# A change to a kernel

A Trainium2 kernel in Tile. Each change is traced through the code before it is run; then its result is given, and at the end why.

## The inputs

From the reference program:

~~~python
D_MODEL = 1024
BATCH = 1
SEQ = 2048
DEPTH = 1
GLA_HEADS = 4
GLA_VAL_WIDTH = D_MODEL // 2
GLA_DV = GLA_VAL_WIDTH // GLA_HEADS
GLA_DK = GLA_DV // 2
GLA_KEY_WIDTH = GLA_HEADS * GLA_DK
GLA_GATE_RANK = 16
GLA_TAU = 16.0
GLA_CHUNK = 64
ATT_WIDTH = D_MODEL - GLA_VAL_WIDTH
ATT_HEAD_DIM = 64
ATT_HEADS = ATT_WIDTH // ATT_HEAD_DIM
ROT_DIM = ATT_HEAD_DIM // 4
ROPE_THETA = 500000.0
DILATED_PATTERNS = ((128, 1), (512, 4), (2048, 16))
MIX_WIDTH = GLA_VAL_WIDTH + ATT_WIDTH
IN_WIDTH = 2 * GLA_KEY_WIDTH + 2 * GLA_VAL_WIDTH + 2 * GLA_GATE_RANK + 3 * ATT_WIDTH
MOE_GROUPS = 4
MOE_EXPERTS_PER_GROUP = 8
MOE_N_EXPERTS = MOE_GROUPS * MOE_EXPERTS_PER_GROUP
MOE_TOP_K = 2
MOE_D_FF = D_MODEL // 2
MOE_BLOCK = 128
EPS = 1e-6
NEG_INF = -1e30
kernel_name = 'hybrid_gla_dilated_attn_hier_moe'
_drawn_inputs = setup_inputs
def setup_inputs(seed: int = 0) -> dict:
    key = jax.random.key(seed)
    ks = jax.random.split(key, 18)
    def nrm(k, shape, scale):
        return jax.random.normal(k, shape, jnp.float32) * scale
    return {
        'x': nrm(ks[0], (BATCH, SEQ, D_MODEL), 1.0),
        'norm1_w': 1.0 + nrm(ks[1], (DEPTH, D_MODEL), 0.02),
        'w_in': nrm(ks[2], (DEPTH, D_MODEL, IN_WIDTH), D_MODEL ** -0.5),
        'gla_fwd_gate_w': nrm(ks[3], (DEPTH, GLA_GATE_RANK, GLA_KEY_WIDTH), GLA_GATE_RANK ** -0.5),
        'gla_fwd_gate_b': nrm(ks[4], (DEPTH, GLA_KEY_WIDTH), 0.1),
        'gla_bwd_gate_w': nrm(ks[5], (DEPTH, GLA_GATE_RANK, GLA_KEY_WIDTH), GLA_GATE_RANK ** -0.5),
        'gla_bwd_gate_b': nrm(ks[6], (DEPTH, GLA_KEY_WIDTH), 0.1),
        'gla_norm_w': 1.0 + nrm(ks[7], (DEPTH, GLA_DV), 0.02),
        'w_out': nrm(ks[8], (DEPTH, MIX_WIDTH, D_MODEL), MIX_WIDTH ** -0.5),
        'norm2_w': 1.0 + nrm(ks[9], (DEPTH, D_MODEL), 0.02),
        'router_group_w': nrm(ks[10], (DEPTH, D_MODEL, MOE_GROUPS), D_MODEL ** -0.5),
        'router_group_b': nrm(ks[11], (DEPTH, MOE_GROUPS), 0.01),
        'router_expert_w': nrm(ks[12], (DEPTH, MOE_GROUPS, D_MODEL, MOE_EXPERTS_PER_GROUP), D_MODEL ** -0.5),
        'router_expert_b': nrm(ks[13], (DEPTH, MOE_GROUPS, MOE_EXPERTS_PER_GROUP), 0.01),
        'expert_w_gate': nrm(ks[14], (DEPTH, MOE_N_EXPERTS, D_MODEL, MOE_D_FF), D_MODEL ** -0.5),
        'expert_w_up': nrm(ks[15], (DEPTH, MOE_N_EXPERTS, D_MODEL, MOE_D_FF), D_MODEL ** -0.5),
        'expert_w_down': nrm(ks[16], (DEPTH, MOE_N_EXPERTS, MOE_D_FF, D_MODEL), MOE_D_FF ** -0.5),
        'final_norm_w': 1.0 + nrm(ks[17], (D_MODEL,), 0.02),
    }
def setup_inputs(seed=0):
    import zlib
    import numpy as np
    out = dict(_drawn_inputs(seed))
    spreads = {}
    factors = {'router_group_b': 4.781, 'router_expert_b': 3.526, 'final_norm_w': 2.877}
    for name, (base, spread) in spreads.items():
        noise = np.random.default_rng([zlib.crc32(name.encode()), seed]).standard_normal(out[name].shape)
        drawn = base * np.exp(spread * noise) if base else spread * noise
        out[name] = __import__('jax').numpy.asarray(drawn.astype(out[name].dtype))
    for name, factor in factors.items():
        out[name] = (out[name] * factor).astype(out[name].dtype)
    return out
~~~

## The kernel

This version passes the check below. Parts that the changes do not touch are left out, as marked.

~~~python
import math
from contextlib import ExitStack
from itertools import zip_longest
import numpy as np
import concourse.bass as bass
import concourse.tile as tile
from concourse import mybir
from concourse.bass import ds
from concourse.masks import make_identity
from concourse._compat import with_exitstack
F32 = mybir.dt.float32
F32R = mybir.dt.float32r
BF16 = mybir.dt.bfloat16
I32 = mybir.dt.int32
# ... lines 15 to 17 left out
ALU = mybir.AluOpType
AX = mybir.AxisListType
PSUM = bass.MemoryType.PSUM
DRAM = bass.MemoryType.DRAM
P = 128
S = 2048
D = 1024
KD = D // P
NQ = 4
TQ = S // NQ
EPS = 1e-6
NEG = -1e30
NE = 32
NWIDE = 16
# ... lines 32 to 38 stand in the diff
ATT_LAG = 4
LEAD = 3
NFIX = 1
CUTS = 2
FRONT = 4
YSB = 3
# ... lines 45 to 51 stand in the diff
EARLY_LOW = {1: 14, 2: 15, 3: 15}
NRAW, NSPL, CRAW = 8, 4, 6
PPB = 5
PSS, PSO, PSG = 4, 1, 2
C_GQ, C_GK, C_GV, C_GG, C_LR = 0, 256, 512, 1024, 1536
C_AQ, C_AK, C_AV = 1568, 2080, 2592
def f32(ap):
    return ap.bitcast(F32)
def host_constants():
    t = np.arange(S, dtype=np.float32)
    inv = np.float32(500000.0) ** (-(np.arange(0, 16, 2, dtype=np.float32) / np.float32(16)))
    ang = t[:, None] * inv.astype(np.float32)[None, :]
    cos, sin = np.cos(ang).T.astype(np.float32), np.sin(ang).T.astype(np.float32)
    one, zero = np.ones((48, S), np.float32), np.zeros((48, S), np.float32)
    ropec = np.tile(np.concatenate([cos, cos, one], 0), (2, 1))
# ... lines 67 to 75 left out
def tile_trunk(ctx, tc, x, norm1_w, w_in, gfw, gfb, gbw, gbb, gnw, w_out, norm2_w, rgw, rgb, rew, reb,
               ewg, ewu, ewd, fnw, ropec, ropes, amask, out):
    nc = tc.nc
    V, A, G, T, SY = nc.vector, nc.scalar, nc.gpsimd, nc.tensor, nc.sync
# ... lines 80 to 82 left out
    uS = [scratch("uhi", (NQ - 2, P, KD * TQ)), scratch("ulo", (NQ - 2, P, KD * TQ))]
    qS = scratch("q", (8, 130, S))
    khS, klS = scratch("khi", (8, 64, S)), scratch("klo", (8, 64, S))
    vS = scratch("v", (S, 512))
    gvS = scratch("gv", (S, 512))
    ggS = scratch("gg", (S, 512))
    gqS = scratch("gq", (256, S))
    gkS = scratch("gk", (256, S))
    lrS = scratch("lr", (96, S))
    lseS = scratch("lse", (3, 8, S))
    attS = scratch("att", (512, S))
    glaS = scratch("gla", (S, 512))
    hS = scratch("h", (S, D))
    uS2 = scratch("u2", (S, D))
    xS = scratch("xlist", (2, NE))
    cp = ctx.enter_context(tc.tile_pool(name="cp", bufs=1, reuse_waits="tile"))
    ident = cp.tile([P, P], F32, name="ident")
    make_identity(nc, ident)
    mhalf = cp.tile([P, 16], F32, name="mhalf")
    V.memset(mhalf, -0.5)
    xr = x[0]
    by_class = lambda t: t.rearrange("(l c) n -> c l n", c=16)
    def row_bcast(w, n):
        return bass.AP(tensor=w.tensor, offset=w.offset, ap=[[0, P], [1, n]])
# ... lines 107 to 111 left out
    def split(dst_hi, dst_lo, src, low=None):
        A.copy(dst_hi, src)
        (low or V).tensor_tensor(dst_lo, src, f32(dst_hi), op=ALU.subtract)
    def w_stat(pm, u, w, m0, m, cuts=1):
        ps = pm.tile([P, 512], F32, name="psm")
        (uh, ul), (wh, wl) = u, w
        for c in range(cuts):
            ts = slice(512 // cuts * c, 512 // cuts * (c + 1))
            for k in range(KD):
                T.matmul(ps[:m, ts], wh[:, k, m0:m0 + m], uh[:, k, ts], start=(k == 0), stop=False)
                T.matmul(ps[:m, ts], wh[:, k, m0:m0 + m], ul[:, k, ts], start=False, stop=False)
                T.matmul(ps[:m, ts], wl[:, k, m0:m0 + m], uh[:, k, ts], start=False, stop=(k == KD - 1))
        return ps
    def x_stat(pm, u, w, i, n):
        ps = pm.tile([P, 512], F32, name="psm")
        (uh, ul), (wh, wl) = u, w
        sl = slice(i * P, (i + 1) * P)
        for k in range(KD):
            T.matmul(ps[:, :n], uh[:, k, sl], wh[:, k, :n], start=(k == 0), stop=False)
            T.matmul(ps[:, :n], uh[:, k, sl], wl[:, k, :n], start=False, stop=False)
            T.matmul(ps[:, :n], ul[:, k, sl], wh[:, k, :n], start=False, stop=(k == KD - 1))
# ... lines 133 to 135 left out
    def block(p, b):
        if p == 2:
            return (lambda t: t[:, b::16]), (lambda t: duo(t, b)), am[:, 768:896], 0
        st, c, j, nj = (1, 0, b, 16) if p == 0 else (4, *divmod(b, 4), 4)
# ... lines 140 to 143 left out
    def joint_lse(half, pS, tiles):
        hs = slice(4 * half, 4 * half + 4)
# ... lines 146 to 149 left out
        V.tensor_tensor(V_l, V_l, mine(nm), op=ALU.subtract)
        ps = pS.tile([P, 512], F32, name="psS")
# ... lines 152 to 157 left out
        yield
# ... lines 159 to 164 left out
        yield
# ... lines 166 to 172 left out
        V.tensor_tensor(R, R, M[:, None, :].to_broadcast([64, 3, P]), op=ALU.subtract)
# ... lines 174 to 176 left out
        yield
        A.activation(Z, Z, AF.Ln)
        V.tensor_tensor(Z, Z, M, op=ALU.add)
# ... lines 180 to 183 left out
        yield
    with ExitStack() as ca:
# ... lines 186 to 189 left out
        def load_w(pool, c0, n, low=None):
            wh = pool.tile([P, KD, pool_w[pool]], F32R, name="wh")[:, :, :n]
            wl = pool.tile([P, KD, pool_w[pool]], F32R, name="wl")[:, :, :n]
# ... lines 193 to 197 left out
        with ExitStack() as c1:
# ... lines 199 to 204 left out
            U, XT, POW = {}, {}, {}
# ... lines 206 to 247 left out
                ct = [ev.tile([P, 512], F32, name=n) for n in ("cs", "sn")]
# ... lines 249 to 257 left out
            for i in range(4):
# ... lines 259 to 262 left out
                nxt = norm_tile(0, i + 1) if i < 3 else None
                turn_tile(0, i, xs)
                xs = nxt
            for q in range(NQ):
                cs, sn = rope_load(q)
# ... lines 268 to 334 left out
        with ExitStack() as c2:
            wp = c2.enter_context(tc.tile_pool(name="wp", bufs=2, reuse_waits="tile"))
# ... lines 337 to 399 left out
            def maxima(h):
                aq, kk = MX.pop(h)
                for p in range(3):
                    for b0 in range(0, 16, 2):
# ... lines 404 to 406 left out
                        for i in range(2):
                            qa, ka, _, _ = block(p, b0 + i)
# ... lines 409 to 414 left out
                        for i in range(2):
# ... lines 416 to 422 left out
                            V.tensor_tensor_reduce(st[:, :n], o, ma, scale=-0.125, scalar=3e38, op0=ALU.add, op1=ALU.min,
                                                   accum_out=nm[:, col:col + 1])
                            je = sp.tile([P, 256], BF16, name="je", bufs=2)
                            A.activation(je[:, :n], st[:, :n], AF.Exp, bias=nm[:, col:col + 1], scale=-1.0,
                                         accum_out=zt[:, col:col + 1])
# ... lines 428 to 444 left out
            nxt = load_w(wp, *jobs[0][1:3])
            for n, (q, c0, nc_, dst, d0) in enumerate(jobs):
# ... lines 447 to 455 left out
                if n + 1 < len(jobs):
                    nxt = load_w(wp, *jobs[n + 1][1:3])
# ... lines 458 to 472 left out
    with ExitStack() as cb:
# ... lines 474 to 510 left out
        ATT, VAL, OUTS = {}, {}, {}
# ... lines 512 to 521 left out
        def att_scores(h, p, blocks):
# ... lines 523 to 536 left out
            for e, b in enumerate(blocks):
                ks, qs, _, _ = block(p, b)
# ... lines 539 to 546 left out
        def att_values(h, p, blocks, pts):
# ... lines 548 to 555 left out
            for e, b in enumerate(blocks):
# ... lines 557 to 560 left out
                cs = lambda k: slice(None) if p == 0 else slice(b // 4, 4 * k, 4)
# ... lines 562 to 573 left out
        def att_out(h):
            po, _ = OUTS.pop(h)
# ... lines 576 to 643 left out
        def gla_prep(g):
# ... lines 645 to 648 left out
            for i4 in range(4):
                sl = quarters()[i4]
# ... lines 651 to 665 left out
        def gla_scan(g):
# ... lines 667 to 673 left out
            for n8 in range(0, 31, GC):
# ... lines 675 to 687 left out
                yield
            GD[g] = qd, ki, v, ss
        def gla_out(g):
            qd, ki, v, ss = GD.pop(g)
            cols = slice(128 * g, 128 * g + 128)
            def scores(i4):
                sc = psG.tile([P, 8, 64], F32, name="psg")
                for n in range(8):
                    nn = 8 * i4 + n
                    for r in (slice(0, 64), slice(64, 128)):
# ... lines 698 to 701 left out
            def values(i4, at):
# ... lines 703 to 713 left out
                A.copy(oe, po)
# ... lines 715 to 721 left out
            def gated(oe, sg):
                vr = gs.tile([P, 4], F32, name="vr")
                o2 = gs.tile([P, P], F32, name="o2", bufs=1)
                for i in range(4):
                    A.activation(o2, oe[:, i], AF.Square, accum_out=vr[:, i:i + 1])
                V.tensor_scalar(vr, vr, 1.0 / P, EPS, op0=ALU.mult, op1=ALU.add)
                G.tensor_tensor(vr, vr, mhalf[:, 0:4], op=ALU.pow)
# ... lines 729 to 733 left out
            yield
            done = None
            for i4 in range(4):
                sg = gate_load(i4)
                nxt = scores(i4 + 1) if i4 < 3 else None
                yield
                oe = values(i4, as_)
                as_ = nxt
                if done:
                    A.dma_start(*done)
                yield
# ... lines 745 to 747 left out
                yield
            A.dma_start(*done)
        def both(a, b):
            live = [a, b]
            while live:
                for x in list(live):
                    try:
                        next(x)
                        yield
                    except StopIteration:
                        live.remove(x)
        def gla_ready(g):
            if g < 4:
                if g:
                    yield from gla_decay(g, psG)
                yield from gla_prep(g)
        def all_gla():
# ... lines 765 to 767 left out
            for _ in range(GLA_WAIT):
                yield
            yield from gla_ready(0)
            for g in range(4):
                yield from gla_scan(g)
                if g < 3:
                    gla_load(g + 1)
                yield from both(gla_out(g), gla_ready(g + 1))
# ... lines 776 to 782 left out
        for n, _ in enumerate(attention()):
            if n in (2, 8, 14, 20):
                next(work3, None)
            cred += GLA_RATE
            while cred >= 1:
                next(work2, None)
                cred -= 1
        for _ in work2:
            pass
    cg.close()
    dp = ctx.enter_context(tc.tile_pool(name="dp", bufs=1, side="right", reuse_waits="tile"))
    iota32 = dp.tile([P, NE], F32, name="iota32")
    G.iota(iota32, pattern=[[1, NE]], base=0, channel_multiplier=0, allow_small_or_imprecise_dtypes=True)
    iotar = dp.tile([P, ROWS], F32, name="iotar")
    G.iota(iotar, pattern=[[1, ROWS]], base=0, channel_multiplier=0, allow_small_or_imprecise_dtypes=True)
    tok1 = dp.tile([P, 16], F32, name="tok1")
    G.iota(tok1, pattern=[[P, 16]], base=1, channel_multiplier=1, allow_small_or_imprecise_dtypes=True)
    eid = dp.tile([P, 32], F32, name="eid")
    pos = dp.tile([P, 32], F32, name="pos")
    cw = dp.tile([P, 32], F32, name="cw")
    cnt = dp.tile([P, NE], F32, name="cnt")
    key = dp.tile([P, NE], F32, name="key")
    order = dp.tile([1, NE], U32, name="order")
    idx = dp.tile([P, NE + NGRP], I32, name="idx")
    ids = dp.tile([P, NE], I32, name="ids")
    wtab = dp.tile([P, NE], F32, name="wtab")
    idso = dp.tile([CAPX, NWIDE], I32, name="idso")
# ... lines 810 to 816 stand in the diff
    seq = [0] + narrow[:FRONT]
    del narrow[:FRONT]
    close = [w for w in reversed(wide[:-1]) if (w + 1) % 4][:len(wide) - len(narrow)]
    for w in wide:
        seq.append(w)
        if w not in close:
            seq.append(narrow.pop(0))
    seq += range(NE - NLAST, NE)
    todo = []
    for n, r in enumerate(seq):
        todo += [("up", r, 0), ("up", r, 1)]
        if n:
            todo += [("dn", seq[n - 1], 0), ("dn", seq[n - 1], 1)]
        todo += [("up", r, 2), ("up", r, 3)]
    todo += [("dn", seq[-1], 0), ("dn", seq[-1], 1)]
    rw = ctx.enter_context(tc.tile_pool(name="rw", bufs=1, side="right", reuse_waits="tile"))
    RAW, CH, DL, regs, used = {}, {}, {}, {}, set()
    spool = {}
    def raw_slot(n, dt=F32):
        return (rw if n < CRAW else spool["wk"]).tile([P, 4, 512], dt, name=f"raw{n}")
    def split_slots(n):
        return [(spool["wk"] if n else rw).tile([P, 4, 512], F32R, name=f"{w}{n}") for w in ("whi", "wlo")]
    def raw_load(i):
        kind, r, c = todo[i]
        if r >= NFIX and r not in regs:
            regs[r] = SY.value_load(order[0:1, r:r + 1], min_val=0, max_val=NE - 1)
        part = lambda w: w[0][ds(regs[r], 1) if r >= NFIX else slice(r, r + 1)].rearrange("o (c k p) f -> p (o c) k f", p=P, k=2)[:, c]
        raw = RAW[i] = raw_slot(i % NRAW)
        if kind == "up":
            one = SY.dma_start(raw[:, 0:2], part(ewg))
            DL[i] = SY.dma_start(raw[:, 2:4], part(ewu)).ins
        else:
            one = SY.dma_start(raw.rearrange("p (k n) f -> p k (n f)", k=2), part(ewd))
            DL[i] = one.ins
        if i >= NRAW:
            tc.add_manual_dep(one.ins, DL[i - (LQ if i > NRAW + LEAD or i < NRAW + 2 else LQ0)].name, mybir.DependencyInfo(mybir.DependencyClass.Sync, mybir.DependencyReason.DATA))
    def done(i):
        used.add(i)
        while len(RAW) < len(todo) and len(RAW) - NRAW in used:
            raw_load(len(RAW))
    def parts(i, high, low=None):
        raw = RAW[i]
        hi, lo = split_slots(i % NSPL)
        (A.copy if high is A else high.tensor_copy)(hi, raw)
        CH[todo[i]] = hi, lo, [f32(hi), f32(lo)] if todo[i][1] == seq[0] else [raw]
        def lower():
            low.tensor_tensor(lo, raw, f32(hi), op=ALU.subtract)
            if todo[i][1] >= NWIDE or todo[i][1] == seq[0]:
                done(i)
        return lower
    with ExitStack() as cc:
        wo = cc.enter_context(tc.tile_pool(name="wo", bufs=1, reuse_waits="tile"))
        mp = cc.enter_context(tc.tile_pool(name="mp", bufs=2, reuse_waits="tile"))
        rs_ = cc.enter_context(tc.tile_pool(name="rs", bufs=2, reuse_waits="tile"))
        pco = cc.enter_context(tc.tile_pool(name="pco", bufs=4, space=PSUM, reuse_waits="tile"))
        pct = cc.enter_context(tc.tile_pool(name="pct", bufs=2, space=PSUM, reuse_waits="tile"))
        pcr = cc.enter_context(tc.tile_pool(name="pcr", bufs=2, space=PSUM, reuse_waits="tile"))
        n2b = wo.tile([P, D], F32, name="n2b")
        A.dma_start(n2b, row_bcast(norm2_w, D))
        wr = wo.tile([P, KD, 64], F32, name="wr")
# ... lines 877 to 883 left out
        A.dma_start(rb[:, 0:4], row_bcast(rgb, 4))
        A.dma_start(rb[:, 4:36], row_bcast(reb, 32))
        upper = wo.tile([P, P], BF16, name="upper")
        V.memset(upper, 1.0)
        G.affine_select(out=upper, in_=upper, pattern=[[1, P]], compare_op=ALU.is_gt, fill=0.0, base=0,
                        channel_multiplier=-1)
# ... lines 890 to 895 left out
        eint = wo.tile([P, 1], I32, name="eint")
        G.iota(eint, pattern=[[0, 1]], base=0, channel_multiplier=1)
        kint = wo.tile([P, 1], I32, name="kint")
        V.tensor_scalar(kint, eint, 5, 1, op0=ALU.arith_shift_right, op1=ALU.bitwise_and)
        V.tensor_scalar(eint, eint, 31, None, op0=ALU.bitwise_and)
# ... lines 901 to 905 left out
        V.tensor_scalar(first, ecol, float(NFIX), 2e6, op0=ALU.is_lt, op1=ALU.mult)
        V.tensor_tensor(first, first, ecol, op=ALU.subtract)
# ... lines 908 to 916 left out
        C = {}
        def mix_load(i):
            t0 = i * P
            at = mp.tile([P, 4, P], F32, name="at")
            gl = mp.tile([P, 512], F32, name="gl")
            SY.dma_start(gl, by_class(glaS)[i])
            (SY if i > 1 else A).dma_start(at, attS[:, t0:t0 + P].rearrange("(j p) t -> p j t", p=P))
            xt = mp.tile([P, D], F32, name="xt2")
            C["x"] = SY.dma_start(xt, by_class(xr)[i]).ins
            mh = mp.tile([P, KD, P], F32R, name="mh")
            ml = mp.tile([P, KD, P], F32R, name="ml")
# ... lines 928 to 933 left out
        def mix_out(i):
            t0 = i * P
            xt, mh, ml = C.pop(i)
            po = [pco.tile([P, 512], F32, name="po") for _ in range(2)]
            for k in range(KD):
# ... lines 939 to 942 left out
                for n in range(2):
                    T.matmul(po[n], ml[:, k], WO[k][:, 0, 512 * n:512 * n + 512], start=False, stop=(k == KD - 1))
            h = mp.tile([P, D], F32, name="h", bufs=1)
            for n in range(2):
                V.tensor_tensor(h[:, 512 * n:512 * n + 512], po[n], xt[:, 512 * n:512 * n + 512], op=ALU.add)
            SY.dma_start(hS[t0:t0 + P, :], h)
            u2 = mp.tile([P, D], F32, name="u2")
            junk = mp.tile([P, D], BF16, name="junk", bufs=1)
            sq = rs_.tile([P, 1], F32, name="sq", bufs=4)
            for n in range(2):
                sl = slice(512 * n, 512 * n + 512)
                V.tensor_tensor(u2[:, sl], h[:, sl], n2b[:, sl], op=ALU.mult)
            A.activation(junk, h, AF.Square, accum_out=sq)
            V.tensor_scalar(sq, sq, 1.0 / D, EPS, op0=ALU.mult, op1=ALU.add)
            C["pow", i] = G.tensor_tensor(sq, sq, mhalf[:, 0:1], op=ALU.pow).ins
            C[i] = u2, sq
        def route_in(i):
            u2, sq = C.pop(i)
            uT = mp.tile([P, KD, P], F32, name="uT", bufs=1)
            for hf in range(2):
# ... lines 963 to 966 left out
                (A.copy if hf else V.tensor_copy)(uT[:, 4 * hf:4 * hf + 4], ps)
            A.activation(u2, u2, AF.Copy, scale=sq)
            SY.dma_start(uS2[i * P:i * P + P, :], u2)
            C[i] = uT, sq
        def route(i):
            uT, sq = C.pop(i)
            pr = pcr.tile([P, 512], F32, name="pr")
            for k in range(KD):
                T.matmul(pr[64 * (k % 2):64 * (k % 2) + 64, P:2 * P], wr[:, k], uT[:, k], start=(k < 2), stop=(k >= KD - 2),
                         skip_group_check=True)
            lt = rs_.tile([P, P], F32, name="lt")
            A.copy(lt, pr[:, P:2 * P])
            T.matmul(pr[:, 0:36], lt, pick, start=True, stop=True, skip_group_check=True)
            V.scalar_tensor_tensor(lg[:, i, 0:4], pr[:, 0:4], sq, rb[:, 0:4], op0=ALU.mult, op1=ALU.add)
            V.scalar_tensor_tensor(lg[:, i, 8:40], pr[:, 4:36], sq, rb[:, 4:36], op0=ALU.mult, op1=ALU.add)
# ... lines 982 to 1001 left out
            A.activation(ge, lg[:, i, 0:4], AF.Exp, bias=ngm, accum_out=gz)
            td = rs_.tile([P, 1], F32, name="td")
            V.tensor_tensor(td, tmx[:, i, 1:2], tmx[:, i, 0:1], op=ALU.subtract)
            C["exp", i] = A.activation(td, td, AF.Exp).ins
# ... lines 1006 to 1009 left out
            for kk in range(2):
                a_ = 2 * i + kk
                V.tensor_scalar(oh[:, a_], iota32, tf[:, kk:kk + 1], None, op0=ALU.is_equal)
                V.tensor_tensor(ohsum[:, a_ + 1], ohsum[:, a_], oh[:, a_], op=ALU.add)
                V.tensor_scalar(va[:, kk, 0], iota32, tf[:, kk:kk + 1], tok1[:, i:i + 1], op0=ALU.is_equal, op1=ALU.mult)
                V.tensor_scalar(va[:, kk, 1], iota32, tf[:, kk:kk + 1], cw[:, a_:a_ + 1], op0=ALU.is_equal, op1=ALU.mult)
            C[i] = va
        def place(i):
            pk = pcr.tile([P, 512], F32, name="pr")
            ohr = rs_.tile([P, 2, ROWS], F32, name="ohr")
            two = slice(2 * i, 2 * i + 2)
            T.matmul(pk[:, 0:64], ones, ohsum[:, two].rearrange("p a e -> p (a e)"), start=True, stop=False)
            T.matmul(pk[:, 0:64], upper, oh[:, two].rearrange("p a e -> p (a e)"), start=False, stop=True)
            for kk in range(2):
                a_ = 2 * i + kk
                jk = rs_.tile([P, NE], F32, name="jk")
                V.scalar_tensor_tensor(jk, pk[:, 32 * kk:32 * kk + 32], 1.0, oh[:, a_], op0=ALU.mult, op1=ALU.mult,
                                       accum_out=pos[:, a_:a_ + 1])
                V.tensor_scalar(ohr[:, kk], iotar, pos[:, a_:a_ + 1], None, op0=ALU.is_equal)
            C[i] = C[i], ohr
        def tabulate(i):
            va, ohr = C.pop(i)
# ... lines 1032 to 1036 left out
        def ranks():
# ... lines 1038 to 1042 left out
            V.scalar_tensor_tensor(kcol, pc[:, 32:33], 32.0, ecol, op0=ALU.mult, op1=ALU.subtract)
            V.scalar_tensor_tensor(key, pc[:, 0:NE], 32.0, iota32, op0=ALU.mult, op1=ALU.subtract)
# ... lines 1045 to 1047 left out
            A.copy(cnt, pc[:, 0:NE])
            jr = rs_.tile([P, NE], F32, name="jr")
            rcol = rs_.tile([P, 1], F32, name="rcol")
            V.scalar_tensor_tensor(jr, key, kcol, onef, op0=ALU.is_gt, op1=ALU.mult, accum_out=rcol)
            for e in range(2):
                V.tensor_scalar(perm[e], iota32, rcol, kind[:, e:e + 1], op0=ALU.is_equal, op1=ALU.mult)
# ... lines 1054 to 1070 left out
        pi = pcr.tile([P, 512], F32, name="pr")
        pw = pct.tile([P, 4, P], F32, name="pst2").rearrange("p a n -> p (a n)")
        for e, ps in ((0, pi), (1, pw)):
            T.matmul(ps[:, 0:NE], tabs[:, 0:P], perm[e], start=True, stop=True)
            T.matmul(ps[0:CAPX, NE:NE + NWIDE], tabs[:, P:ROWS], perm[e][:, 0:NWIDE], start=True, stop=True)
        V.tensor_scalar(idx[:, 0:NE], pi[:, 0:NE], -1.0, 0.0, op0=ALU.add, op1=ALU.max)
        io = rs_.tile([CAPX, NWIDE], F32, name="io")
        V.tensor_scalar(io, pi[0:CAPX, NE:NE + NWIDE], -1.0, 0.0, op0=ALU.add, op1=ALU.max)
        for e in range(P // CAPX):
            V.tensor_copy(idx[CAPX * e:CAPX * e + CAPX, NE:NE + NGRP],
                          io.rearrange("p (g e) -> p e g", e=P // CAPX)[:, e])
        def past(dst, src, base):
            none = rs_.tile([P, NE], F32, name="none")
            none = none[0:dst.shape[0], 0:dst.shape[1]]
            V.tensor_scalar(none, src, 0.0, float(NOROW), op0=ALU.is_equal, op1=ALU.mult)
            V.tensor_tensor(dst, none, base, op=ALU.add)
        past(ids, pi[:, 0:NE], idx[:, 0:NE])
# ... lines 1088 to 1095 stand in the diff
        wk = ce.enter_context(tc.tile_pool(name="wk", bufs=1, reuse_waits="tile"))
        spool["wk"] = wk
        xq = ce.enter_context(tc.tile_pool(name="xq", bufs=2, reuse_waits="tile"))
        hq = ce.enter_context(tc.tile_pool(name="hq", bufs=2, reuse_waits="tile"))
        pg = ce.enter_context(tc.tile_pool(name="pg", bufs=6, space=PSUM, reuse_waits="tile"))
        po_ = ce.enter_context(tc.tile_pool(name="po_", bufs=1, space=PSUM, reuse_waits="tile"))
        ptp = ce.enter_context(tc.tile_pool(name="ptp", bufs=1, space=PSUM, reuse_waits="tile"))
        XT, XW, XG, UP, HM, HW, DN = {}, {}, {}, {}, {}, {}, {}
        EW = P // CAPX
        def gather(r):
            XG[r] = xq.tile([P, D], F32, name="xg")
            G.indirect_dma_start(out=XG[r], out_offset=None, in_=uS2[:],
                                 in_offset=bass.IndirectOffsetOnAxis(ap=idx[:, r:r + 1], axis=0))
            if r < NWIDE and r % EW == 0:
                b = NE + r // EW
                XG[b] = xq.tile([P, D], F32, name="xg2", bufs=1)
                G.indirect_dma_start(out=XG[b], out_offset=None, in_=uS2[:],
                                     in_offset=bass.IndirectOffsetOnAxis(ap=idx[:, b:b + 1], axis=0))
        def turn(b, hf):
            xg = XG[b]
            ps = ptp.tile([P, 4, P], F32, name="pse")
            for j in range(4):
                T.transpose(ps[:, j, :], xg[:, (4 * hf + j) * P:(4 * hf + j + 1) * P], ident)
            return ps
        def feed(r, hf):
            if hf == 0:
                XT[r] = [xq.tile([P, KD, P], F32R, name=n) for n in ("xh", "xl")]
            sl = slice(4 * hf, 4 * hf + 4)
            xh, xl = XT[r]
            split(xh[:, sl], xl[:, sl], turn(r, hf))
        def feed_side(r, hf):
# ... lines 1127 to 1129 left out
            if hf == 0:
                XW[b] = xq.tile([P, KD, P], F32, name="xw", bufs=1)
            A.copy(XW[b][:, 4 * hf:4 * hf + 4], turn(b, hf))
# ... lines 1133 to 1139 left out
        def up(r, c):
            xh, xl = XT[r]
            if c == 0:
                UP[r] = [pg.tile([P, 512], F32, name="pg") for _ in range(2)]
                UP[r].append(po_.tile([P, 512], F32, name="po") if r < NWIDE else None)
            pgt = UP[r]
            hi, lo, raw = CH.pop(("up", r, c))
            for n in range(2):
                for kk in range(2):
                    k = 2 * c + kk
                    T.matmul(pgt[n], xh[:, k], hi[:, 2 * n + kk], start=(k == 0), stop=False)
                    T.matmul(pgt[n], xl[:, k], hi[:, 2 * n + kk], start=False, stop=False)
                    T.matmul(pgt[n], xh[:, k], lo[:, 2 * n + kk], start=False, stop=(k == KD - 1))
            if pgt[2] is not None:
                xw = XW[NE + r // EW]
                rows = slice(CAPX * (r % EW), CAPX * (r % EW) + CAPX)
                side(pgt[2], lambda kk: xw[:, 2 * c + kk, rows], raw, lambda n, kk: 2 * n + kk, c == 0, c == 3)
                if r != seq[0]:
                    done(todo.index(("up", r, c)))
        yw4 = hq.tile([P, D], F32, name="yw", bufs=1)
        def hidden(r):
            del XT[r]
            g_, u_, o_ = UP.pop(r)
            hm = hq.tile([P, 512], F32, name="hm")
# ... lines 1164 to 1166 left out
            if o_ is not None:
                tg = hq.tile([CAPX, 2, 512], F32, name="tg", bufs=1)
                for n in range(2):
                    A.copy(tg[:, n], o_[CAPX * (2 * n + 1):CAPX * (2 * n + 2)])
                for n in range(2):
                    V.tensor_tensor(tg[:, n], o_[CAPX * 2 * n:CAPX * (2 * n + 1)], tg[:, n], op=ALU.add)
                HW[r] = tg
        def hidden_side(r):
            if r not in HW:
                return
            tg = HW[r]
            hw = tg[:, 0]
            A.activation(hw, hw, AF.Silu)
            V.scalar_tensor_tensor(hw, tg[:, 1], wto[:, r:r + 1], hw, op0=ALU.mult, op1=ALU.mult)
            HW[r] = hw
        def down_in(r):
            hm = HM.pop(r)
            hh = hq.tile([P, 4, P], F32R, name="hh")
            hl = hq.tile([P, 4, P], F32R, name="hl")
# ... lines 1186 to 1190 left out
        def down_in_side(r):
            hw = HW.pop(r, None)
            if hw is None:
                return
            ww = hq.tile([P, 4, CAPX], F32, name="hwT", bufs=1)
# ... lines 1196 to 1198 left out
            A.copy(ww, ps)
            DN[r][2] = ww
        def down(r, c, beside=False):
            hh, hl, ww, yp = DN[r]
            if c == 0:
                yp += [pg.tile([P, 512], F32, name="pg") for _ in range(2)]
                if ww is not None:
                    yp.append(pg.tile([P, 512], F32, name="pg") if beside else po_.tile([P, 512], F32, name="po"))
            hi, lo, raw = CH.pop(("dn", r, c))
            for n in range(2):
                for kk in range(2):
                    k = 2 * c + kk
                    T.matmul(yp[n], hh[:, k], hi[:, 2 * kk + n], start=(k == 0), stop=False)
                    T.matmul(yp[n], hl[:, k], hi[:, 2 * kk + n], start=False, stop=False)
                    T.matmul(yp[n], hh[:, k], lo[:, 2 * kk + n], start=False, stop=(k == 3))
            if ww is not None:
                side(yp[2], lambda kk: ww[:, 2 * c + kk], raw, lambda n, kk: 2 * kk + n, c == 0, c == 1)
                if r != seq[0]:
                    done(todo.index(("dn", r, c)))
# ... lines 1218 to 1229 stand in the diff
                A.copy(ysb[:, 512 * n:512 * n + 512], yp[n])
            G.indirect_dma_start(out=hS[:], out_offset=out_rows(ids[:, r:r + 1]), in_=ysb, in_offset=None,
                                 bounds_check=S - 1, oob_is_err=False, compute_op=ALU.add)
        def down_out_side(r):
            _, _, ww, yp = DN.pop(r)
            if ww is None:
                return
            z = CAPX * (r % EW)
            yw = yw4[z:z + CAPX]
            for n in range(2):
                A.copy(yw[:, 512 * n:512 * n + 512], yp[2][CAPX * (2 * n + 1):CAPX * (2 * n + 2)])
            for n in range(2):
                cs = slice(512 * n, 512 * n + 512)
                V.tensor_tensor(yw[:, cs], yp[2][CAPX * 2 * n:CAPX * (2 * n + 1)], yw[:, cs], op=ALU.add)
            G.indirect_dma_start(out=hS[:], out_offset=out_rows(idso[:, r:r + 1]), in_=yw, in_offset=None,
                                 bounds_check=S - 1, oob_is_err=False, compute_op=ALU.add)
        def overflow():
            HB = NE // 2
            big = hq.tile([P, HB, NE], F32, name="big", bufs=1)
            t = {n: hq.tile([P, NE], F32, name="x" + n, bufs=1) for n in ("rk", "cap", "n", "in", "out", "ex", "ps")}
            def table(dst, inner, outer, op, scale=None):
                for hf in range(2):
                    js = slice(HB * hf, HB * hf + HB)
                    wide = lambda a: a[:, None, :].to_broadcast([P, HB, NE])
                    V.tensor_tensor(big, wide(inner), outer[:, js, None].to_broadcast([P, HB, NE]), op=op)
                    if scale is not None:
                        V.tensor_tensor(big, big, wide(scale), op=ALU.mult)
                    V.tensor_reduce(dst[:, js], big, axis=AX.X, op=ALU.add)
                    yield
            yield from table(t["rk"], key, key, ALU.is_gt)
            V.tensor_scalar(t["cap"], t["rk"], float(NWIDE), float(CAPX), op0=ALU.is_lt, op1=ALU.mult)
            V.tensor_scalar(t["cap"], t["cap"], float(P), None, op0=ALU.add)
            V.tensor_tensor(t["n"], cnt, t["cap"], op=ALU.subtract)
            V.tensor_scalar(t["n"], t["n"], 0.0, 127.0, op0=ALU.max, op1=ALU.add)
            yield
            xi = hq.tile([P, NE], I32, name="xi", bufs=1)
            V.tensor_copy(xi, t["n"])
            V.tensor_scalar(xi, xi, 7, None, op0=ALU.arith_shift_right)
            V.tensor_copy(t["n"], xi)
            yield
# ... lines 1270 to 1273 left out
            V.tensor_tensor(t["out"], t["in"], t["n"], op=ALU.subtract)
            yield
            yield from table(t["ex"], t["in"], iota32, ALU.is_le)
            V.tensor_scalar(xexp, t["ex"][0:1], float(NE - 1), None, op0=ALU.min)
            V.scalar_tensor_tensor(t["cap"], t["out"], -128.0, t["cap"], op0=ALU.mult, op1=ALU.add)
            yield
            yield from table(t["ps"], iota32, t["ex"], ALU.is_equal, t["cap"])
            V.scalar_tensor_tensor(t["ps"], iota32, 128.0, t["ps"], op0=ALU.mult, op1=ALU.add)
            G.dma_start(xS[0:1], t["ex"][0:1])
            G.dma_start(xS[1:2], t["ps"][0:1])
        for n in range(CRAW, NRAW):
# ... lines 1285 to 1289 left out
        for n, t in EARLY_LOW.items():
            with tc.issue_after(C["pow", t]):
                low[n]()
        gather(seq[0])
        with tc.issue_after(routed):
            feed(seq[0], 0)
            feed(seq[0], 1)
            feed_side(seq[0], 0)
            feed_side(seq[0], 1)
        gather(seq[1])
        nxt = iter([2 * len(todo)] + list(range(LEAD + 1, 2 * len(todo))))
        def ahead(step):
            n = next(nxt)
# ... lines 1303 to 1308 stand in the diff
                r, p, q = (seq[m] if 0 <= m < NE else None for m in (n, n - 1, n + 1))
                beside = p is not None and r is not None and max(p, r) < NWIDE
                if p is not None:
                    hidden(p)
                low = ahead(0)
                if p is not None:
                    hidden_side(p)
                if r is not None:
                    up(r, 0)
# ... lines 1318 to 1323 stand in the diff
                low()
                if p is not None:
                    down_in_side(p)
                    low = ahead(2)
                    feed_side(q, 0)
                    down(p, 0, beside)
                    low()
                    low = ahead(3)
                    feed_side(q, 1)
                    down(p, 1)
                    low()
                    down_out(p)
                if n + 1 < NE:
                    feed(seq[n + 1], 0)
                    if n + 2 < NE:
                        gather(seq[n + 2])
                low = ahead(4)
# ... lines 1341 to 1346 stand in the diff
                    feed(seq[n + 1], 1)
                low = ahead(5)
# ... lines 1349 to 1394 stand in the diff
        nx = nc.values_load(xnum[0:1, 0:1], min_val=0, max_val=NE)
        with tc.For_i(0, nx, 1) as j:
            reg = SY.value_load(xexp[0:1, ds(j, 1)], min_val=0, max_val=NE - 1)
            xb = xq.tile([P, 2], F32, name="xb")
            for n in range(2):
                one_ = xS[n:n + 1, ds(j, 1)]
                SY.dma_start(xb[:, n:n + 1], bass.AP(tensor=one_.tensor, offset=one_.offset, ap=[[0, P], [1, 1]]))
            rel = xq.tile([P, 32], F32, name="rel")
            far = xq.tile([P, 32], F32, name="far")
            V.tensor_scalar(rel, pos, xb[:, 1:2], float(NOROW), op0=ALU.subtract, op1=ALU.add)
            V.tensor_scalar(far, eid, xb[:, 0:1], None, op0=ALU.is_equal)
            V.tensor_tensor(rel, rel, far, op=ALU.mult)
            V.tensor_scalar(rel, rel, -float(NOROW), None, op0=ALU.add)
            tw = xq.tile([P, 32, 2], F32, name="tw")
# ... lines 1409 to 1411 left out
            for a_ in range(32):
                oh = xq.tile([P, P], F32, name="oh", bufs=2)
                V.tensor_scalar(oh, iotar[:, 0:P], rel[:, a_:a_ + 1], None, op0=ALU.is_equal)
                T.matmul(pp_, oh, tw[:, a_], start=(a_ == 0), stop=(a_ == 31))
            wt = xq.tile([P, 1], F32, name="wt")
            V.tensor_copy(wt, pp_[:, 1:2])
            ix0 = xq.tile([P, 1], I32, name="ix0")
            V.tensor_scalar(ix0, pp_[:, 0:1], -1.0, 0.0, op0=ALU.add, op1=ALU.max)
            ixf = xq.tile([P, 1], F32, name="ixf")
            V.tensor_scalar(ixf, pp_[:, 0:1], 0.0, float(NOROW), op0=ALU.is_equal, op1=ALU.mult)
            ix = xq.tile([P, 1], I32, name="ix")
            V.tensor_tensor(ix, ixf, ix0, op=ALU.add)
            xg = xq.tile([P, D], F32, name="xg")
            G.indirect_dma_start(out=xg, out_offset=None, in_=uS2[:],
                                 in_offset=bass.IndirectOffsetOnAxis(ap=ix0[:, 0:1], axis=0))
            xT = xq.tile([P, KD, P], F32, name="xT")
            for hf in range(2):
                ps = px.tile([P, 4, P], F32, name="ps1")
                for jj in range(4):
                    T.transpose(ps[:, jj, :], xg[:, (4 * hf + jj) * P:(4 * hf + jj + 1) * P], ident)
                V.tensor_copy(xT[:, 4 * hf:4 * hf + 4], ps)
            gu = []
            for n, src in enumerate((ewg, ewu)):
                w = xq.tile([P, KD, 512], F32, name=f"w{n}")
                SY.dma_start(w, src[0][ds(reg, 1)].rearrange("o (k p) f -> p (o k) f", p=P))
                ps = px.tile([P, 512], F32, name=f"psg{n}", bufs=1)
                for k in range(KD):
                    T.matmul(ps, xT[:, k], w[:, k], start=(k == 0), stop=(k == KD - 1))
                gu.append(ps)
            hm = xq.tile([P, 512], F32, name="hm")
            A.activation(hm, gu[0], AF.Silu)
            V.tensor_tensor(hm, hm, gu[1], op=ALU.mult)
            hT = xq.tile([P, 4, P], F32, name="hT")
            ps = px.tile([P, 4, P], F32, name="ps1")
            for jj in range(4):
                T.transpose(ps[:, jj, :], hm[:, jj * P:(jj + 1) * P], ident)
            V.tensor_copy(hT, ps)
            w = xq.tile([P, 4, D], F32, name="wd")
            SY.dma_start(w, ewd[0][ds(reg, 1)].rearrange("o (k p) f -> p (o k) f", p=P))
            ysb = xq.tile([P, D], F32, name="ysb")
            for n in range(2):
                yp = px.tile([P, 512], F32, name="psy")
                for k in range(4):
                    T.matmul(yp, hT[:, k], w[:, k, 512 * n:512 * n + 512], start=(k == 0), stop=(k == 3))
                V.tensor_scalar(ysb[:, 512 * n:512 * n + 512], yp, wt[:, 0:1], None, op0=ALU.mult)
            G.indirect_dma_start(out=hS[:], out_offset=bass.IndirectOffsetOnAxis(ap=ix[:, 0:1], axis=0), in_=ysb,
                                 in_offset=None, bounds_check=S - 1, oob_is_err=False, compute_op=ALU.add)
    again = nc.values_load(xany[0:1, 0:1], min_val=0, max_val=1)
# ... lines 1460 to 1471 stand in the diff
                t0 = i * P
                h = fp.tile([P, D], F32, name="fh")
                (SY if i % 2 else A).dma_start(h, hS[t0:t0 + P, :])
                o = fp.tile([P, D], F32, name="fo")
                sq = fp.tile([P, 1], F32, name="fsq")
                A.activation(o, h, AF.Square, accum_out=sq)
                V.tensor_scalar(sq, sq, 1.0 / D, EPS, op0=ALU.mult, op1=ALU.add)
                G.tensor_tensor(sq, sq, mhalf[:, 0:1], op=ALU.pow)
                V.scalar_tensor_tensor(o, h, sq, fb, op0=ALU.mult, op1=ALU.mult)
                G.dma_start(by_class(out[0])[i], o)
_INS = ["x", "norm1_w", "w_in", "gla_fwd_gate_w", "gla_fwd_gate_b", "gla_bwd_gate_w", "gla_bwd_gate_b", "gla_norm_w",
        "w_out", "norm2_w", "router_group_w", "router_group_b", "router_expert_w", "router_expert_b",
        "expert_w_gate", "expert_w_up", "expert_w_down", "final_norm_w"]
def kernel(**inputs):
# ... lines 1486 to 1490 left out
    for name, a in given:
        a = np.ascontiguousarray(a)
        arrays[f"in_{name}_dram"] = a
        args.append(nc.dram_tensor(f"in_{name}_dram", a.shape, mybir.dt.from_np(a.dtype), kind="ExternalInput").ap())
    args.append(nc.dram_tensor("out_0_dram", (1, S, D), F32, kind="ExternalOutput").ap())
# ... lines 1496 to 1499 left out
~~~

## The check

Each version is built for the chip and then run in the instruction-level simulator with its race detector on. The run must end, and the outputs must be finite and agree with the reference within bounds. A version can fail by a data race, a semaphore race, a deadlock, NaN or inf, wrong values, a read of memory that it has not written, or a refusal by the build. The simulator fills memory that was never written with NaN and refuses most reads of bytes that still belong to an earlier tile. Tile gives a tile its slot at its first write; tiles of one tag take their slots in the order in which the code first writes them, while other ready work may be reordered; a deadlock over slots is found when the kernel is built.

## Change 1, to the kernel above

~~~diff
--- before.py
+++ after.py
@@ -32,7 +32,7 @@
 CAPX = 32
 NGRP = NWIDE * CAPX // P
 ROWS = P + CAPX
-NLAST = 2
+NLAST = 3
 NOROW = 1 << 20
 GLA_RATE = 0.9
 GLA_WAIT = 6
@@ -45,7 +45,6 @@
 LQ, LQ0 = 4, 2
 POOLS = 42
 MAN = {mybir.EngineType.PE, mybir.EngineType.Activation, mybir.EngineType.DVE}
-FDVE = (1, 3, 6, 8, 11, 13, 15)
 WRB = 3
 PRE_AT = 8
 EARLY = {1: 13, 2: 13, 3: 15}
@@ -810,7 +809,7 @@
     wto = dp.tile([CAPX, NWIDE], F32, name="wto")
     xnum = dp.tile([1, 1], I32, name="xnum")
     xany = dp.tile([1, 1], I32, name="xany")
-    tokl = dp.tile([P, NLAST, 2], F32, name="tokl")
+    idl = dp.tile([P, 2, NLAST], I32, name="idl")
     xexp = dp.tile([1, NE], I32, name="xexp")
     narrow = list(range(NWIDE, NE - NLAST))
     wide = list(range(1, NWIDE))
@@ -1088,8 +1087,10 @@
         past(idso, pi[0:CAPX, NE:NE + NWIDE], io)
         V.tensor_copy(wtab, pw[:, 0:NE])
         routed = V.tensor_copy(wto, pw[0:CAPX, NE:NE + NWIDE]).ins
-        for e in range(2):
-            V.tensor_scalar(tokl[:, :, e], pi[:, NE - NLAST:NE], -1.0 - e * D, None, op0=ALU.add)
+        lastids = ids[:, NE - NLAST:NE]
+        V.tensor_scalar(idl[:, 0], lastids, 127, 4, op0=ALU.bitwise_and, op1=ALU.logical_shift_left)
+        V.tensor_scalar(idl[:, 1], lastids, 7, None, op0=ALU.arith_shift_right)
+        V.tensor_tensor(idl[:, 0], idl[:, 0], idl[:, 1], op=ALU.add)
     cw_.close()
     YL = {}
     with ExitStack() as ce:
@@ -1218,12 +1219,8 @@
         out_rows = lambda t: bass.IndirectOffsetOnAxis(ap=t, axis=0)
         def down_out(r):
             yp = DN[r][3]
-            if r >= NE - NLAST:
-                y = raw_slot(r % 2, F32R)
-                for n in range(2):
-                    A.copy(y[:, n], yp[n])
-                    V.tensor_tensor(y[:, 2 + n], yp[n], f32(y[:, n]), op=ALU.subtract)
-                YL[r] = y
+            if r == NE - 1:
+                YL[r] = yp
                 return
             ysb = hq.tile([P, D], F32, name="ysb", bufs=YSB)
             for n in range(2):
@@ -1303,6 +1300,55 @@
             if n < len(todo):
                 return parts(n, A, G if POOLS >> step & 1 else V)
             return lambda: None
+        HP, STORES = [], []
+        def final_load():
+            fb = xq.tile([P, D], F32, name="xg2", bufs=1)
+            SY.dma_start(fb, row_bcast(fnw, D))
+            for i in range(16):
+                if i < 2:
+                    h = (xq.tile([P, KD, P], F32, name="xw", bufs=1).rearrange("p k t -> p (k t)"), hq.tile([P, D], F32, name="yw", bufs=1))[i]
+                elif i % 2 == 0:
+                    t = raw_slot(i // 2).rearrange("p (a k) f -> p a (k f)", a=2)
+                    h = t[:, 0]
+                else:
+                    h = t[:, 1]
+                SY.dma_start(h, hS[P * i:P * i + P, :])
+                HP.append(h)
+            return fb
+        def normed(h, fb):
+            junk = hq.tile([P, D], BF16, name="big", bufs=1)
+            sq = hq.tile([P, 1], F32, name="fsq", bufs=4)
+            A.activation(junk, h, AF.Square, accum_out=sq)
+            V.tensor_scalar(sq, sq, 1.0 / D, EPS, op0=ALU.mult, op1=ALU.add)
+            G.tensor_tensor(sq, sq, mhalf[:, 0:1], op=ALU.pow)
+            return lambda: V.scalar_tensor_tensor(h, h, sq, fb, op0=ALU.mult, op1=ALU.mult)
+        def final_rows(fb):
+            late = None
+            for i in range(17):
+                nxt = normed(HP[i], fb) if i < 16 else None
+                if late:
+                    late()
+                    STORES.append(SY.dma_start(by_class(out[0])[i - 1], HP[i - 1]).ins)
+                late = nxt
+                yield
+        def last_gather():
+            for z in range(NLAST):
+                t = (xq.tile([P, D], F32, name="xg"), xq.tile([P, D], F32, name="xg"), hq.tile([P, D], F32, name="tg", bufs=1))[z] if False else \
+                    (hq.tile([P, D], F32, name="tg", bufs=1) if z == 2 else xq.tile([P, D], F32, name="xg"))
+                r = NE - NLAST + z
+                G.indirect_dma_start(out=t, out_offset=None, in_=hS[:],
+                                     in_offset=bass.IndirectOffsetOnAxis(ap=idx[:, r:r + 1], axis=0))
+                XL.append(t)
+        XL = []
+        def last_rows(z, fb):
+            t = XL[z]
+            normed(t, fb)()
+            after = STORES if z == 0 else STORES[-1:]
+            one = G.indirect_dma_start(out=out[0], out_offset=bass.IndirectOffsetOnAxis(ap=idl[:, 0, z:z + 1], axis=0), in_=t,
+                                       in_offset=None, bounds_check=S - 1, oob_is_err=False).ins
+            for x in after:
+                tc.add_manual_dep(one, x.name, mybir.DependencyInfo(mybir.DependencyClass.Sync, mybir.DependencyReason.DATA))
+            STORES.append(one)
         spread = overflow()
         with tc.manual_schedule(engines=MAN):
             for n in range(NE + 1):
@@ -1318,6 +1364,9 @@
                 if p is not None:
                     down_in(p)
                 low()
+                if n == NE:
+                    for _ in range(4):
+                        next(final, None)
                 low = ahead(1)
                 if r is not None:
                     up(r, 1)
@@ -1341,6 +1390,9 @@
                 if r is not None:
                     up(r, 2)
                 low()
+                if n == NE - 1:
+                    for _ in range(2):
+                        next(final, None)
                 if p is not None:
                     down_out_side(p)
                 if n + 1 < NE:
@@ -1349,46 +1401,29 @@
                 if r is not None:
                     up(r, 3)
                 low()
+                if n == NE - 1:
+                    for _ in range(2):
+                        next(final, None)
                 if n:
                     next(spread, None)
-            for _ in spread:
+                if n == NE - NLAST:
+                    for _ in spread:
+                        pass
+                    fb = final_load()
+                    final = final_rows(fb)
+                if n == NE - 1:
+                    last_gather()
+            for _ in final:
                 pass
-        fb = xq.tile([P, D], F32, name="xg2", bufs=1)
-        SY.dma_start(fb, row_bcast(fnw, D))
-        HP = []
-        rest = [raw_slot(n) for n in range(2, NRAW)] + [f32(t) for t in split_slots(0)]
-        for j, t in enumerate(rest):
-            t = t.rearrange("p (a k) f -> p a (k f)", a=2)
-            SY.dma_start(t, hS[2 * P * j:2 * P * j + 2 * P, :].rearrange("(a p) n -> p a n", p=P))
-            HP += [t[:, 0], t[:, 1]]
-        iotaf = xq.tile([P, D], F32, name="xg")
-        G.iota(iotaf, pattern=[[1, D]], base=0, channel_multiplier=0, allow_small_or_imprecise_dtypes=True)
-        OH = {}
-        for z in range(NLAST):
+            y = raw_slot(0)
             for e in range(2):
-                OH[z, e] = xq.tile([P, D], F32R, name=("xh", "xl")[e])
-                V.tensor_scalar(OH[z, e], iotaf, tokl[:, z, e:e + 1], None, op0=ALU.is_equal)
-        for i in range(16):
-            h = HP[i]
-            e, c = divmod(i, 8)
-            for n in range(2):
-                sl = slice(512 * n, 512 * n + 512)
-                ps = pg.tile([P, 512], F32, name="pg")
-                terms = [(OH[z, e][:, c * P:c * P + P], YL[NE - NLAST + z][:, 2 * w + n]) for z in range(NLAST) for w in range(2)]
-                for q, (o, y) in enumerate(terms):
-                    T.matmul(ps, o, y, start=(q == 0), stop=(q == len(terms) - 1))
-                V.tensor_tensor(h[:, sl], ps, h[:, sl], op=ALU.add)
-            junk = hq.tile([P, D], F32, name="ysb", bufs=YSB)
-            sq = hq.tile([P, 1], F32, name="fsq", bufs=4)
-            A.activation(junk, h, AF.Square, accum_out=sq)
-            V.tensor_scalar(sq, sq, 1.0 / D, EPS, op0=ALU.mult, op1=ALU.add)
-            G.tensor_tensor(sq, sq, mhalf[:, 0:1], op=ALU.pow)
-            if i in FDVE:
-                V.scalar_tensor_tensor(h, h, sq, fb, op0=ALU.mult, op1=ALU.mult)
-            else:
-                A.activation(h, h, AF.Copy, scale=sq)
-                G.tensor_tensor(h, h, fb, op=ALU.mult)
-            SY.dma_start(by_class(out[0])[i], h)
+                cs = slice(512 * e, 512 * e + 512)
+                V.tensor_tensor(XL[2][:, cs], YL[NE - 1][e], XL[2][:, cs], op=ALU.add)
+            for e in range(2):
+                A.copy(y[:, e], YL[NE - 1][e])
+            YL[NE - 1] = y
+            for z in range(NLAST):
+                last_rows(z, fb)
     with ExitStack() as cx:
         xq = cx.enter_context(tc.tile_pool(name="xx", bufs=1, reuse_waits="tile"))
         px = cx.enter_context(tc.tile_pool(name="px", bufs=2, space=PSUM, reuse_waits="tile"))
@@ -1460,12 +1495,9 @@
     with ExitStack() as cf:
         fp = cf.enter_context(tc.tile_pool(name="fp", bufs=6, reuse_waits="tile"))
         with tc.For_i(0, again, 1) as _:
-            for z in range(NLAST):
-                for w in range(2):
-                    r = NE - NLAST + z
-                    G.indirect_dma_start(out=hS[:], out_offset=bass.IndirectOffsetOnAxis(ap=ids[:, r:r + 1], axis=0),
-                                         in_=f32(YL[r][:, 2 * w:2 * w + 2]).rearrange("p k f -> p (k f)"), in_offset=None,
-                                         bounds_check=S - 1, oob_is_err=False, compute_op=ALU.add)
+            G.indirect_dma_start(out=hS[:], out_offset=bass.IndirectOffsetOnAxis(ap=ids[:, NE - 1:NE], axis=0),
+                                 in_=YL[NE - 1][:, 0:2].rearrange("p k f -> p (k f)"), in_offset=None,
+                                 bounds_check=S - 1, oob_is_err=False, compute_op=ALU.add)
             fb = fp.tile([P, D], F32, name="fb", bufs=1)
             SY.dma_start(fb, row_bcast(fnw, D))
             for i in range(16):
~~~

### Trace

1. The diff, hunk by hunk.
   - `NLAST` goes from 2 to 3, which touches `narrow`, `seq` and `todo`.
   - `FDVE` goes.
   - `tokl` [P,2,2] F32 becomes `idl` [P,2,3] I32.
   - `idl` is computed from `ids` on the vector engine.
   - `down_out` keeps only expert 31, as its PSUM tiles `yp`.
   - New helpers: `final_load` (tags `xg2`, `xw`, `yw`, `raw1`..`raw7`), `normed` (tags `big`, `fsq`), `final_rows`, `last_gather` (tags `xg`, `tg`) and `last_rows` (scatter into `out`).
   - Loop hooks: `next(final)` at n=31 and n=32, `final_load` at the end of n=29, `last_gather` at the end of n=31.
   - The one-hot tail becomes `y = raw_slot(0)`, adds into `XL[2]`, copies and three scatters.
   - The `again` loop adds expert 31 only.

2. `seq` with the new constant. `narrow` is 16..28, 13 entries, of which 4 go to the front and 9 remain. `wide` is 1..15. `close` takes `len(wide) - len(narrow)` = 6: 14, 13, 12, 10, 9, 8. So 15 wide and 9 narrow follow the first 5, making 29, and 29, 30, 31 close the list at positions 29, 30, 31. `narrow.pop(0)` runs exactly 9 times, so nothing runs out. `seq[27]` is 15 and `seq[28]` is 28.

3. Is `idl` right? Internal row t = 128i + l belongs at output row 16l + i, by `"(l c) n -> c l n"` with c=16. `(t & 127) << 4` plus `t >> 7` gives that. For an empty slot `ids` is `NOROW` = 1048576: the first half is 0, the second 8192, and 8192 exceeds `S - 1` = 2047, so `bounds_check` drops it. All operands are I32 in SBUF, and the sums are below 2^24, where the Trainium skill (VectorE) says the fp32 ALU is exact. Closed.

4. Could a token of two late experts get a stale row? `down_out(29)` is in n=30 and `down_out(30)` in n=31, both before `last_gather` at the end of n=31, so the gathered rows hold 29 and 30. Expert 31 is added to `XL[2]` only, and z=2 is scattered last: `after = STORES if z == 0 else STORES[-1:]` chains the three. A token of 29 and 31 is overwritten by its complete row. In the `again` path `hS` lacks only expert 31, and that is what is added. The values agree.

5. Names that move. In `last_gather`, `(...)[z] if False else (...)` never evaluates the tuple, so `xg` is taken for z=0 and 1 and `tg` for z=2. `tg` is 2·512·4 = 4096 bytes per partition in both uses. `big` is 16·32·4 = 2048 bytes, and the bf16 junk is 1024·2 = 2048; `spread` is exhausted before the first `normed`. `xw` was last read by `up(15, ...)` at n=27, `yw` by `down_out_side(15)` at n=28. `final` is bound at n=29, before its first `next` at n=31. These close.

6. The raw slots remain: are `raw1`..`raw7` free of later weight loads when `final_load` claims them at the end of n=29? The count of `ahead` calls decides. n=0 has `p` None, so steps 0, 1, 4, 5 run: 4 calls. Every later n makes 6. By the end of n=29 there have been 4 + 29·6 = 178 calls. `nxt` yields a dummy first, then 4, 5, 6, ..., so call k (k ≥ 2) yields k+2, and call 178 yields 180.
   Cross-check: iteration n consumes six todo items; n=29 takes 172..177, and 180 is three ahead, which agrees with `LEAD = 3`.

7. How many loads exist by then? `len(todo)` is 32·6 = 192. `done(i)` issues loads while `len(RAW) - NRAW in used`, with `NRAW` = 8. The items of narrow experts become used in `lower`, and the wide ones were finished by `down(15, ...)` at n=28. So used is 0..180, the last load issued is 188, and 189, 190, 191 are still to come. Loads 181..188 sit in slots 5, 6, 7, 0, 1, 2, 3, 4. The missing three go to 189 % 8 = 5, 190 % 8 = 6 and 191 % 8 = 7.

8. `final_load` runs `raw_slot(i // 2)` for even i: i=2 takes `raw1`, i=10 takes `raw5`, i=12 `raw6`, i=14 `raw7`. Same pools and names as `raw_load` (`rw` for n<6, `wk` for 6 and 7), each with `bufs=1`. The order of first writes to tag `raw5` is therefore: load 181, then rows 10 and 11 of `hS`, then load 189, which is issued in n=30 by `done(181)`.

9. Does the row tile leave `raw5` before load 189 is needed? Its last accesses are the multiply and the store of rows 10 and 11. `final_rows` prepares row i at its i-th step and stores row i-1 in that step, so row 11 is stored at i=12, the thirteenth `next`. The hooks give 2+2 at n=31 and 4 at n=32, eight in all, reaching i=7. The rest runs in `for _ in final`, after the loop.

10. Who needs load 189? Call 187 yields 189. n=30 holds calls 179..184 and n=31 holds 185..190, so `parts(189, ...)` is step 2 of n=31: `A.copy` of the raw tile. The result is consumed by `up(31, 3)` in the same n.
    Everything is inside `tc.manual_schedule(engines=MAN)`, with `MAN` naming PE, Activation and DVE, so ACT keeps the code's order. That copy stands on ACT ahead of `A.activation(junk, h, AF.Square, ...)` for rows 10 and 11.
    The cycle: the copy of load 189 waits for the load; the load waits for slot `raw5`; the slot waits for the Square of rows 10 and 11; those stand behind the copy on ACT.

11. Could other freedom break it? DMA work on SY may be reordered, but tiles of one tag are first written in code order, so load 189 cannot pass the row tile. Slots 6 and 7 repeat the cycle with loads 190 and 191 against rows 12..15. Slots 1..4 hold loads 185..188, read before the rows come in, with no later load; they would be free of it.

12. The tail briefly: `YL[NE - 1] = yp` keeps two PSUM tiles of `pg` (6 buffers), read by the vector adds and the ACT copies in a fixed order. `raw0` had load 184 last, with no later one. Nothing there comes sooner.

13. Weighing: index arithmetic, overwrite order and reused side tags hold. The slot cycle on `raw5`..`raw7` exists on every schedule and needs no data, so the forecast is a deadlock over slots, found when the kernel is built.

Verdict before the run: it deadlocks (chance of passing: 4 in 100).

### Result

The version deadlocked.

~~~text
DeadlockException: Deadlock detected!
Tile raw5_21295 (needed by I-21296, InstDMACopy from kernel.py::845) is waiting for a slot of tag 'raw5' (without tag= or offset=, a tile's tag is its name) of pool 'rw' (bufs=1); all of that tag's slots are held by raw5_21256.
If the tiles on a line above must be live at the same time, raise bufs= for their tag or give some of them another tag.
  line 1528, in kernel: with tile.TileContext(nc, schedule_with_timeline_sim=True) as tc:
~~~

## Trying a fix

Step 10 found it: raw5_21256 fits the tile of rows 10 and 11, and raw5_21295 the write of load 189 into pool rw with bufs=1. final_load must follow the last weight load; done(183) issues load 191 in n=30, so the end of n=30 suffices for raw5 to raw7.

~~~diff
--- before.py
+++ after.py
@@ -1407,5 +1407,5 @@
                 if n:
                     next(spread, None)
-                if n == NE - NLAST:
+                if n == NE - 2:
                     for _ in spread:
                         pass
~~~

Loads 189 to 191 now precede the row tiles, whose slots free once n=31 has split those loads; hooks there reach only rows 0 to 3, in xw, yw and raw1. Rows then include expert 29 and are overwritten by the scatters as before. The scatter of expert 30 waits for all row reads, which closes no cycle. The untested scatter into out[0] and its ordering could still hide a second fault. Chance of passing: 70 in 100.

The patched version passed the check.

The run confirms the cure: the build finds a slot order and the check passes, though the patched version was not run on a chip. "final_load must follow the last weight load" is too strong: by steps 8 and 11 only rows 10 to 15 need it. The patch moves `fb` and rows 0 to 9 as well, and the reads of those rows from `hS` now come after the scatter of expert 29. Splitting `final_load` is another, untested, mend.

## Why change 1 failed

The deciding rule is the slot rule of the check: tiles of one tag are first written in code order, and with `bufs=1` the later one waits until the earlier one's last access. Before the change the tail claimed its raw slots after the loop over n, when every weight load had been issued, so each row tile followed the last load of its tag and no load waited behind one.

On a chip. The build stops while the instructions are being ordered, so no program exists and nothing reaches a chip.

The trace in hindsight. The forecast was right, and steps 7 to 10 decided it and hold. The patched version changes only the iteration in which `final_load` is called and `final` is bound, and it passes, which bears them out.

Step 7 rests partly on left-out lines for the first few items. Step 12 asserts the order of the PSUM reads without quoting a line; the patched version keeps those reads. The result settles the doubt of step 11 whether free DMA order could break the cycle: it did not. The like cycles on `raw6` and `raw7` are not named by the message; the patch moves their row tiles as well. The overwrite order of step 4 still holds with the rows read one iteration later, since `last_gather` and the chained scatters stay as they were.

To carry over. When a tail reuses the slots of a prefetch ring with `bufs=1`, count which loads have been issued at the point of reuse. A tile written ahead of a remaining load of its tag must finish before the instruction that consumes that load, in the engine order the code fixes.
